# A change to a kernel

A Trainium2 kernel in raw Bass. Each change is traced through the code before it is run; then its result is given, and at the end why.

## The inputs

From the reference program:

~~~python
D_MODEL = 1024
BATCH = 1
SEQ = 512
DEPTH = 2
N_MIXERS = 3
D_FF = 2816
LN_EPS = 1e-5
ALPHA = (2 * DEPTH) ** 0.25
BETA = (8 * DEPTH) ** -0.25
GRID_W = 64
NA_HEADS = 16
NA_HEAD_DIM = D_MODEL // NA_HEADS
NA_ROWS = 8
NA_COLS = 16
NA_QB = 16
HGRN_HEAD_DIM = 128
HGRN_HEADS = D_MODEL // HGRN_HEAD_DIM
HGRN_CHUNK = 64
S5_GROUP_CH = 16
S5_STATE = 64
S5_GROUPS = D_MODEL // S5_GROUP_CH
S5_GROUP_BLOCK = 16
N_NA_LAYERS = (DEPTH + N_MIXERS - 1) // N_MIXERS
N_HGRN_LAYERS = (DEPTH + N_MIXERS - 2) // N_MIXERS
N_S5_LAYERS = (DEPTH + N_MIXERS - 3) // N_MIXERS
kernel_name = 'hybrid_na_hgrn2_s5_macaron_deepnorm_encoder'
_drawn_inputs = setup_inputs
def setup_inputs(seed: int = 0) -> dict:
    key = jax.random.key(seed)
    ks = jax.random.split(key, 24)
    d = D_MODEL
    def nrm(k, shape, s):
        return jax.random.normal(k, shape, jnp.float32) * s
    s5_shape = (N_S5_LAYERS, 2, S5_GROUPS, S5_STATE)
    n_idx = jnp.arange(S5_STATE, dtype=jnp.float32)
    return {
        'x': nrm(ks[0], (BATCH, SEQ, d), 1.0),
        'c': nrm(ks[1], (BATCH, d), 1.0),
        'ada_w': nrm(ks[2], (DEPTH, d, 9 * d), d ** -0.5),
        'ada_b': nrm(ks[3], (DEPTH, 9 * d), 0.01),
        'ln_g': 1.0 + nrm(ks[4], (DEPTH, 3, d), 0.01),
        'ln_b': nrm(ks[5], (DEPTH, 3, d), 0.01),
        'ffn_w_in': nrm(ks[6], (DEPTH, 2, d, 2 * D_FF), d ** -0.5),
        'ffn_w_out': nrm(ks[7], (DEPTH, 2, D_FF, d), BETA * D_FF ** -0.5),
        'na_w_qkv': nrm(ks[8], (N_NA_LAYERS, d, 3 * d), d ** -0.5),
        'na_rpb': nrm(ks[9], (N_NA_LAYERS, NA_HEADS, 2 * NA_ROWS - 1, 2 * NA_COLS - 1), 0.1),
        'na_w_out': nrm(ks[10], (N_NA_LAYERS, d, d), BETA * d ** -0.5),
        'hgrn_w_in': nrm(ks[11], (N_HGRN_LAYERS, d, 5 * d), d ** -0.5),
        'hgrn_lb_logits': nrm(ks[12], (2, DEPTH, d), 0.1),
        'hgrn_norm_g': 1.0 + nrm(ks[13], (N_HGRN_LAYERS, d), 0.01),
        'hgrn_w_out': nrm(ks[14], (N_HGRN_LAYERS, d, d), BETA * d ** -0.5),
        's5_a_re': -0.5 + nrm(ks[15], s5_shape, 0.01),
        's5_a_im': math.pi * n_idx + nrm(ks[16], s5_shape, 0.01),
        's5_log_dt': jax.random.uniform(ks[17], (N_S5_LAYERS, 2, S5_GROUPS), jnp.float32, math.log(1e-3), math.log(1e-1)),
        's5_b_re': nrm(ks[18], (N_S5_LAYERS, S5_GROUPS, S5_STATE, S5_GROUP_CH), (2 * S5_GROUP_CH) ** -0.5),
        's5_b_im': nrm(ks[19], (N_S5_LAYERS, S5_GROUPS, S5_STATE, S5_GROUP_CH), (2 * S5_GROUP_CH) ** -0.5),
        's5_c_re': nrm(ks[20], (N_S5_LAYERS, S5_GROUPS, S5_GROUP_CH, S5_STATE), S5_STATE ** -0.5),
        's5_c_im': nrm(ks[21], (N_S5_LAYERS, S5_GROUPS, S5_GROUP_CH, S5_STATE), S5_STATE ** -0.5),
        's5_d': nrm(ks[22], (N_S5_LAYERS, d), 1.0),
        's5_w_out': nrm(ks[23], (N_S5_LAYERS, d, 2 * d), BETA * d ** -0.5),
    }
def setup_inputs(seed=0):
    import zlib
    import numpy as np
    out = dict(_drawn_inputs(seed))
    spreads = {}
    factors = {'ada_b': 7.337, 'na_rpb': 8.0, 'hgrn_lb_logits': 8.0, 'hgrn_norm_g': 8.0}
    for name, (base, spread) in spreads.items():
        noise = np.random.default_rng([zlib.crc32(name.encode()), seed]).standard_normal(out[name].shape)
        drawn = base * np.exp(spread * noise) if base else spread * noise
        out[name] = jnp.asarray(drawn.astype(out[name].dtype))
    for name, factor in factors.items():
        out[name] = (out[name] * factor).astype(out[name].dtype)
    return out
~~~

## The kernel

This version passes the check below. Parts that the changes do not touch are left out, as marked.

~~~python
from contextlib import ExitStack
import concourse.bass as bass
from concourse import mybir
class Phase:
    def __init__(self, kind, iters, body, kt, ffn=None, layer=None, sub=None, half=None, tile0=0, mixer=None, last=False,
                 per_tile=1, ln=None):
        self.kind, self.iters, self.body, self.kt = kind, iters, body, kt
        self.ffn, self.layer, self.sub, self.half, self.tile0 = ffn, layer, sub, half, tile0
        self.mixer, self.last, self.per_tile, self.ln = mixer, last, per_tile, ln
        self.ada = None
class AdaRide:
    def __init__(self, n, ride0, layer, half0, start=0):
        self.n, self.ride0, self.layer, self.half0, self.start = n, ride0, layer, half0, start
P = 128
# ... lines 15 to 21 left out
T = 512
D = 1024
KT = D // P
# ... lines 25 to 43 left out
HEADS = 8
SCORE_BANK = [[3, 4], [2, 7]]
HG_COL = [2, 3, 1, 0, 4]
HG_BANK = [0, 1, 2, 0, 1]
MIX_OUT_BANK = [[0, 1, 2, 4], [5, 0, 1, 2]]
CH = 64
NCH = T // CH
# ... lines 51 to 53 left out
DVE_CENTRED = 4
# ... lines 55 to 61 left out
class Semaphores:
    def __init__(self, sem):
# ... lines 64 to 66 left out
        self.pair_free = sem("pair_free")
        self.silu_done = sem("silu_done")
        self.g32_done = sem("g32_done")
# ... lines 70 to 76 stand in the diff
        self.zeroed = sem("zeroed")
        self.stat_done = sem("stat_done")
        self.mean_taken = sem("mean_taken")
# ... lines 80 to 137 left out
        self.ev_done = sem("ev_done")
# ... lines 139 to 157 left out
        self.am_ready = sem("am_ready")
# ... lines 159 to 177 left out
def plan_phases():
    phases = []
    def add(**k):
        phases.append(Phase(**k))
    for ffn in range(4):
        layer, sub = ffn // 2, ffn % 2
        for half, pairs in enumerate(HALF_PAIRS):
            add(kind="in", ffn=ffn, layer=layer, sub=sub, half=half, iters=pairs // 2, body=4, kt=KT, tile0=half * HALF_PAIRS[0])
            add(kind="out", ffn=ffn, layer=layer, sub=sub, half=half, iters=KT // 2, body=4, kt=pairs // 2, tile0=half * HALF_PAIRS[0],
                last=half == 1, per_tile=2, ln=[0, 2, 3, 5][ffn])
# ... lines 188 to 193 left out
    half, ride = [4, 0], 0
# ... lines 195 to 201 left out
    for n, ph in enumerate(phases):
        ph.n = n
        ph.u0, ph.p0, ph.y0, ph.t0 = unit, pair, otile, stat
        ph.uses, ph.last_user = list(uses), list(last_user)
# ... lines 206 to 217 left out
def build(nc, x_in, c_in, ada_w, ada_b, ln_g, ln_b, ffn_w_in, ffn_w_out, na_w_qkv, na_rpb, na_w_out,
# ... lines 219 to 221 left out
    with ctx:
# ... lines 223 to 231 left out
        zt = [sb(f"zt{i}", [P, T]) for i in range(2)]
        sq = sb("sq", [P, T])
        zsum = sb("zsum", [P, T])
        qsum = sb("qsum", [P, T])
# ... lines 236 to 329 left out
        ps = ctx.enter_context(nc.psum_tensor("ps", [P, 8, 512], F32))
        S = Semaphores(lambda name: ctx.enter_context(nc.semaphore(name)))
# ... lines 332 to 338 left out
        ada = ada_w.rearrange("l (k p) n -> l k p n", p=P)
        def unit_of(ph, i, s):
            return ph.u0 + ph.body * i + s
        def source(ph, i, s):
# ... lines 343 to 347 left out
            if ph.kind == "hg":
                return whg[0, :, :, HG_COL[s], bass.ds(i * P if HG_COL[s] else i * 2 * HD, P)]
            if ph.ffn is None:
                w = wna if ph.mixer == "na" else whgo
                return w[0, :, :, bass.ds(i * (4 * P) + s * P, P)]
            k0 = ph.tile0 + (s % 2) * ph.kt
            return wout[ph.layer, ph.sub, :, k0:k0 + ph.kt, bass.ds(i * (2 * P) + (s // 2) * P, P)]
        def slot_free(eng, sem, ph, i, s):
            if isinstance(i, int) and i == 0:
                if ph.last_user[s] is not None:
                    eng.wait_ge(sem, ph.last_user[s] + 1)
            else:
# ... lines 360 to 366 stand in the diff
                        convert(ph, i, s)
                        finish(ph, i - 1, s)
                        if ride is not None and ph.ada is not None:
                            ride(ph, i, s)
                    end(ph, i - 1)
                first = 1
                if ph.kind in PIPELINED:
                    steps(1)
                    steps(2)
                    first = 3
                if ph.mixer is not None:
                    steps(1)
                else:
# ... lines 380 to 386 stand in the diff
                        finish(ph, ph.iters - 1, s)
                    if ride is not None and nxt is not None and nxt.ada is not None and nxt.ada.start == 0 and s < 4:
                        ride(nxt, 0, s)
                end(ph, ph.iters - 1)
                after(ph, nxt)
                if nxt is not None and nxt.body == 5:
# ... lines 393 to 398 stand in the diff
        def _(sp):
            def load(ph, i, s):
# ... lines 401 to 404 left out
            def ada_loads(ph, i, s):
                ride = i + ph.ada.ride0
                if not (isinstance(ride, int) and ride == 0):
                    if s == 3:
                        sp.wait_ge(S.acc_out_ready, ride + 2)
                    else:
                        sp.wait_ge(S.ada_step, (ride + 1) * (KT - 1) + 2 * s + 2)
# ... lines 412 to 427 left out
            for k in range(2 * KT):
# ... lines 429 to 432 left out
                two = ada[0, k % KT, :, 0:2 * D].rearrange("p (m h c) -> p m h c", m=2, h=2)
                sp.dma_start(boot[k % 7][:].rearrange("p (m c) -> p m c", m=2), two[:, :, k // KT, :]).then_inc(S.boot_loaded[k % 7], 16)
# ... lines 435 to 444 left out
            sp.dma_start(table[:].rearrange("h r c -> (h r) c").rearrange("(a b) c -> a (b c)", b=2), zsum[:, 0:2 * TAB_C]).then_inc(S.tab_init, 16)
# ... lines 446 to 448 left out
            for n, ph in enumerate(phases):
# ... lines 450 to 459 left out
                nxt = phases[n + 1] if n + 1 < len(phases) else None
# ... lines 461 to 478 left out
        def _(act):
            def convert(ph, i, s):
                act.wait_ge(S.w_loaded[s], lot(ph, i, s))
                slot_free(act, S.unit_done, ph, i, s)
                nc.scalar.activation(w_hi[s][:, 0:ph.kt, :], raw[s][:, 0:ph.kt, :], ACT.Copy).then_inc(S.w_hi_done, 1)
            def finish(ph, i, s):
                if ph.kind == "in" and s % 2 == 1:
                    pair = ph.p0 + s // 2 + i * 2
                    act.wait_ge(S.unit_done, unit_of(ph, i, s) + 1)
                    act.wait_ge(S.pair_free, pair + 1)
                    nc.scalar.activation(s_tmp[s // 2][:], ps[:, s - 1, :], ACT.Silu).then_inc(S.silu_done, 1)
                if ph.kind == "out" and ph.last and s % ph.per_tile == ph.per_tile - 1:
                    j = s // ph.per_tile
# ... lines 492 to 498 stand in the diff
                    if s == 0:
                        act.wait_ge(S.unit_done, unit_of(ph, i, s) + 1)
                        if not (isinstance(i, int) and i == 0):
                            act.wait_ge(S.s_mm, i * 2)
                        nc.scalar.activation(q_sb[:, ::-1, ::-1].rearrange("p c r -> p r c"), ps[:, 0, :].rearrange("p (r c) -> p r c", r=ROWS),
                                             ACT.Copy, scale=HD ** -0.5).then_inc(S.q_ready, 1)
                        if not (isinstance(i, int) and i == 0):
                            keys_turned(i - 1)
                    if s == 2:
                        act.wait_ge(S.unit_done, unit_of(ph, i, s) + 1)
                        if not (isinstance(i, int) and i == 0):
                            act.wait_ge(S.vkey_mm, i)
                        v = ps[:, 2 if isinstance(i, int) and i == 0 else 0, :].rearrange("p (r c) -> p r c", r=ROWS)
                        for cb in range(CB):
                            k0 = KEY_START[cb]
                            ins = nc.scalar.activation(v_win[:, cb], v[:, :, k0:k0 + KW], ACT.Copy)
                        ins.then_inc(S.v_ready, 1)
                        if not (isinstance(i, int) and i == 0):
                            second_turned(i - 1)
                        exponent(i, 0)
                        exponent(i, 1)
                if ph.kind == "hg":
                    hgrn_step(ph, i, s)
            def hgrn_step(ph, i, s):
                later = not (isinstance(i, int) and i == 0)
                bank = ps[:, HG_BANK[s], :]
                if s in (0, 1):
# ... lines 526 to 528 left out
                    nc.scalar.activation(f_sig[s][:], bank, ACT.Sigmoid).then_inc(S.ev_done, 1)
# ... lines 530 to 533 left out
                if s == 2:
# ... lines 535 to 538 left out
                    nc.scalar.activation(v_raw[:], bank, ACT.Copy).then_inc(S.ev_done, 1)
# ... lines 540 to 558 left out
                if s == 4:
# ... lines 560 to 563 left out
                    nc.scalar.activation(gt_sig[:], bank, ACT.Sigmoid).then_inc(S.ev_done, 1)
# ... lines 565 to 579 left out
            def square(j):
                act.wait_ge(S.inter_mm, j * 2 + 2)
                nc.scalar.activation(osq[:], ps[:, 7, :], ACT.Square).then_inc(S.osq_done, 1)
# ... lines 583 to 602 left out
            def end(ph, i):
# ... lines 604 to 606 left out
                if ph.kind == "hg" and isinstance(i, int) and i == ph.iters - 1:
                    for d in range(2):
                        hgrn_keys(i, d)
# ... lines 610 to 623 stand in the diff
                n = ph.ln
                if nxt is not None and nxt.body > 3:
                    convert(nxt, 0, 3)
# ... lines 627 to 651 left out
        def _(dve):
# ... lines 653 to 657 left out
            def convert(ph, i, s):
                dve.wait_ge(S.w_hi_done, unit_of(ph, i, s) + 1)
                nc.vector.tensor_tensor(w_lo[s][:, 0:ph.kt, :], raw[s][:, 0:ph.kt, :], w_hi[s][:, 0:ph.kt, :].bitcast(F32),
                                        ALU.subtract).then_inc(S.w_lo_done, 1)
            def finish(ph, i, s):
                if ph.kind == "in" and s % 2 == 1:
# ... lines 664 to 666 left out
                    nc.vector.tensor_tensor(g32[par][:], s_tmp[par][:], ps[:, s, :], ALU.mult).then_inc(S.pair_free, 1)
                    dve.wait_ge(S.pair_free, pair + 3)
                    nc.vector.tensor_scalar(g_hi[:, bass.ds(i * 2 + par, 1)], g32[par][:], 1.0, None, ALU.mult).then_inc(S.g_hi_done, 1)
                    dve.wait_ge(S.g_hi_done, pair + 1)
                    nc.vector.tensor_tensor(g_lo[:, bass.ds(i * 2 + par, 1)], g32[par][:],
                                            g_hi[:, bass.ds(i * 2 + par, 1)].bitcast(F32), ALU.subtract).then_inc(S.g_ready, 1)
                if ph.kind == "out" and s % ph.per_tile == ph.per_tile - 1:
# ... lines 674 to 676 left out
                    m = M[:, ph.ln, :]
                    bank = MIX_OUT_BANK[i][s] if ph.mixer is not None else 4 + j % 2
                    xo = x[:, bass.ds(tile, 1)]
                    if not ph.last:
                        if ph.ln > 0:
                            dve.wait_ge(S.x_ready, KT * ph.ln)
                        nc.vector.scalar_tensor_tensor(out=xo, in0=ps[:, bank, :], scalar=m[:, bass.ds(tile, 1)], in1=xo,
                                                       op0=ALU.mult, op1=ALU.add).then_inc(S.y_read, 1)
                    else:
                        if ph.ffn is None:
# ... lines 687 to 702 stand in the diff
                        attend_0(i - 1)
                    if s == 1:
                        dve.wait_ge(S.unit_done, unit_of(ph, i, s) + 1)
# ... lines 706 to 709 left out
                            attend_1(i - 1)
                    if s == 2:
                        add_bias(i, 0)
# ... lines 713 to 718 stand in the diff
                dve.wait_ge(S.bias_done, head + 1)
                if not (isinstance(j, int) and j == 0):
                    dve.wait_ge(S.pt_mm, head - 1)
                nc.vector.memset(gate[:, hp:hp + 1], 0.0)
                for cb in range(CB):
                    ins = nc.vector.tensor_tensor_reduce(
                        out=p_sb[hp][:, cb], in0=ps[:, SCORE_BANK[hp][cb // 2], (cb % 2) * KEYS:(cb % 2 + 1) * KEYS],
                        in1=bias[hp][:, VARIANT[cb]], scale=1.0, scalar=NEG, op0=ALU.add, op1=ALU.max,
# ... lines 727 to 729 left out
                nc.vector.tensor_scalar(p_neg[hp][:], p_max[hp][:], -1.0, None, ALU.mult).then_inc(S.neg_done, 1)
# ... lines 731 to 738 left out
            def attended(j):
# ... lines 740 to 743 left out
                nc.vector.tensor_scalar(ona_hi[:, bass.ds(j, 1)], zt[0][:], 1.0, None, ALU.mult).then_inc(S.o_hi_done, 1)
# ... lines 745 to 756 left out
            def end(ph, i):
# ... lines 758 to 767 left out
            def hgrn_step(i, s):
                later = not (isinstance(i, int) and i == 0)
                if s in (0, 1):
                    if later:
# ... lines 772 to 780 stand in the diff
                        states(i - 1, 1)
                if s == 3:
                    for d in range(2):
# ... lines 784 to 786 left out
                        nc.vector.tensor_tensor(kk[d][:], kk[d][:], lg[d][:], ALU.mult).then_inc(S.kk_done, 1)
# ... lines 788 to 791 left out
                    for d in range(2):
                        n = i * 2 + d
                        dve.wait_ge(S.e1_done, n + 1)
                        nc.vector.tensor_tensor(e1[d][:], q_raw[:], e1[d][:], ALU.mult).then_inc(S.qq_done, 1)
                if s == 4 and later:
                    normed(i - 1)
            def forget(i, d):
                n = i * 2 + d
                dve.wait_ge(S.ev_done, i * 5 + d + 1)
                nc.vector.tensor_scalar(f_sig[d][:], f_sig[d][:], lb1[:, d, bass.ds(i, 1)], lb[:, d, bass.ds(i, 1)],
                                        ALU.mult, ALU.add).then_inc(S.f_done, 1)
# ... lines 803 to 805 left out
                nc.vector.tensor_scalar(kk[d][:], f_sig[d][:], -1.0, 1.0, ALU.mult, ALU.add).then_inc(S.k1_done, 1)
            def decay(i, d):
                n = i * 2 + d
                step = 1 - 2 * d
                dve.wait_ge(S.am_zero, 3)
                dve.wait_ge(S.lg_done, n + 1)
                nc.vector.tensor_tensor_scan(out=cum[d][:, ::step], data0=keep[d][:, ::step], data1=lg[d][:, ::step],
                                             initial=0.0, op0=ALU.mult, op1=ALU.add).then_inc(S.cum_done, 1)
                dve.wait_ge(S.cum_done, n + 1)
                b = cum[d][:].rearrange("p (c t) -> p c t", t=CH)
                ref = CH // 2 - d
                last = (CH - 1) * (1 - d)
                nc.vector.tensor_tensor(lg[d][:].rearrange("p (c t) -> p c t", t=CH), b,
                                        b[:, :, ref:ref + 1].to_broadcast([P, NCH, CH]), ALU.subtract).then_inc(S.dd_done, 1)
                lo = 1 - d
                fro = d
                nxt = b[:, lo:lo + NCH - 1, ref:ref + 1].rearrange("p a b -> p (a b)")
                end_ = b[:, fro:fro + NCH - 1, last:last + 1].rearrange("p a b -> p (a b)")
                mine = b[:, fro:fro + NCH - 1, ref:ref + 1].rearrange("p a b -> p (a b)")
                g = gam_t[d][:, lo:lo + NCH - 1]
                if not (isinstance(i, int) and i == 0):
                    dve.wait_ge(S.gam_done, n - 1)
                nc.vector.tensor_tensor(g, end_, mine, ALU.subtract).then_inc(S.gs1_done, 1)
                dve.wait_ge(S.gs1_done, n + 1)
                nc.vector.tensor_tensor(g, g, nxt, ALU.add).then_inc(S.gs2_done, 1)
            def masked(j, d):
# ... lines 832 to 834 left out
                if not (isinstance(j, int) and j == 0):
                    dve.wait_ge(S.inter_mm, j * 2)
# ... lines 837 to 843 stand in the diff
                dve.wait_ge(S.gam_done, n + 1)
                order = list(range(NCH))[::1 - 2 * d]
                for m, ch in enumerate(order[:-1]):
# ... lines 847 to 849 left out
                    else:
                        dve.wait_ge(S.st_done, n * (NCH - 1) + m)
                        nc.vector.scalar_tensor_tensor(out=st[d][:, m], in0=st[d][:, m - 1], scalar=gam[d][:, ch:ch + 1],
                                                       in1=new, op0=ALU.mult, op1=ALU.add).then_inc(S.st_done, 1)
            def normed(j):
                dve.wait_ge(S.hrstd_done, j + 1)
                nc.vector.tensor_tensor(on[:], ps[:, 7, :], q_sig[:], ALU.mult).then_inc(S.n1_done, 1)
                dve.wait_ge(S.n1_done, j + 1)
                dve.wait_ge(S.gs_done, j + 1)
                nc.vector.scalar_tensor_tensor(out=on[:], in0=on[:], scalar=vec[:, 2, bass.ds(j, 1)], in1=gt[:],
                                               op0=ALU.mult, op1=ALU.mult).then_inc(S.n2_done, 1)
                dve.wait_ge(S.n2_done, j + 1)
                nc.vector.tensor_scalar(ohg_hi[:, bass.ds(j, 1)], on[:], 1.0, None, ALU.mult).then_inc(S.hhi_done, 1)
# ... lines 863 to 865 left out
            def ada_steps(slot, k, w, width, arrived):
                dve.wait_ge(*arrived)
                if k == 0:
                    if not (isinstance(slot, int) and slot == 0):
                        dve.wait_ge(S.acc_out_ready, slot)
                    nc.vector.tensor_scalar(acc[:, 0:width], w, c_silu[:, 0:1], None, ALU.mult).then_inc(S.ada_step, 1)
                    return
                dve.wait_ge(S.ada_step, slot * (KT - 1) + k)
                if k < KT - 1:
                    nc.vector.scalar_tensor_tensor(out=acc[:, 0:width], in0=w, scalar=c_silu[:, k:k + 1], in1=acc[:, 0:width],
                                                   op0=ALU.mult, op1=ALU.add).then_inc(S.ada_step, 1)
# ... lines 877 to 879 left out
                nc.vector.scalar_tensor_tensor(out=acc_out[:, 0:width], in0=w, scalar=c_silu[:, k:k + 1], in1=acc[:, 0:width],
                                               op0=ALU.mult, op1=ALU.add).then_inc(S.acc_out_ready, 1)
            def ride_ada(ph, i, s):
                ride = i + ph.ada.ride0
                for k in (2 * s, 2 * s + 1):
                    ada_steps(ride + 2, k, ada_raw[s][:, k % 2, :], HM, (S.ada_loaded[s], ride * 16 + 16))
            def take_mods(ph):
# ... lines 887 to 889 left out
                dve.wait_ge(S.ada_reduced, ph.ada.ride0 + ph.iters + 2)
                nc.vector.tensor_tensor(mods[:, layer].rearrange("p a b -> p (a b)")[:, c0:c1],
                                        ps[:, 7, layer * MODS * KT + c0:layer * MODS * KT + c1], vec[:, layer, c0:c1],
                                        ALU.add).then_inc(S.mods_taken, 1)
                dve.wait_ge(S.mods_taken, ph.ada.n + 1)
# ... lines 895 to 914 left out
            def low_parts(n, k):
                dve.wait_ge(S.h32_done, n * KT + k + 1)
                nc.vector.tensor_tensor(h_lo[:, k, :], h32[k % 2][:], h_hi[:, k, :].bitcast(F32), ALU.subtract).then_inc(S.h_ready, 1)
            def after(ph, nxt):
# ... lines 919 to 939 left out
                def centre(k):
                    nc.vector.tensor_tensor(x[:, k, :], x[:, k, :], ps[:, 6, :], ALU.subtract).then_inc(S.cent_done, 1)
                def normalise(k):
                    if k < DVE_CENTRED:
                        dve.wait_ge(S.cent_done, DVE_CENTRED * n + k + 1)
                    else:
                        dve.wait_ge(S.pool_cent_done, (KT - DVE_CENTRED) * n + k - DVE_CENTRED + 1)
                    nc.vector.tensor_tensor(x[:, k, :], x[:, k, :], ps[:, 7, :], ALU.mult).then_inc(S.norm_done, 1)
                blocks = T // P
                dve.wait_ge(S.stat_done, 2 * n + 1)
                nc.vector.tensor_copy(tok[:, 0], ps[:, 6, 0:blocks]).then_inc(S.mean_taken, 1)
                dve.wait_ge(S.mean_taken, n + 1)
                nc.vector.tensor_tensor(tok[:, 1], tok[:, 0], tok[:, 0], ALU.mult).then_inc(S.tok_done, 1)
                dve.wait_ge(S.tok_done, 2 * n + 1)
                dve.wait_ge(S.stat_done, 2 * n + 2)
                nc.vector.scalar_tensor_tensor(out=tok[:, 2], in0=ps[:, 7, 0:blocks], scalar=EPS, in1=tok[:, 1],
                                               op0=ALU.add, op1=ALU.subtract).then_inc(S.tok_done, 1)
                dve.wait_ge(S.tok_done, 2 * n + 2)
                nc.vector.tensor_scalar(tok[:, 2], tok[:, 2], EPS, None, ALU.max).then_inc(S.var_done, 1)
                dve.wait_ge(S.sd_done, n + 1)
                nc.vector.reciprocal(tok[:, 3], tok[:, 2]).then_inc(S.rstd_done, 1)
# ... lines 961 to 980 stand in the diff
                dve.wait_ge(S.rstd_done, NLN)
                nc.vector.scalar_tensor_tensor(out=tok[:, 1], in0=tok[:, 0], scalar=-1.0, in1=tok[:, 3],
                                               op0=ALU.mult, op1=ALU.mult).then_inc(S.shift_done, 1)
                dve.wait_ge(S.fin_in, 16 * 4)
                for m, h in enumerate(FIN_DVE):
                    dve.wait_ge(S.fin_mm, FIN_TURNED[h])
                    nc.vector.scalar_tensor_tensor(out=out_half(h), in0=ps[:, FIN_BANK[h], :], scalar=tok[:, 0, h // 2:h // 2 + 1],
                                                   in1=last_gain(h), op0=ALU.subtract, op1=ALU.mult).then_inc(S.fin_centred, 1)
                    dve.wait_ge(S.fin_centred, m + 1)
                    nc.vector.scalar_tensor_tensor(out=out_half(h), in0=out_half(h), scalar=tok[:, 3, h // 2:h // 2 + 1],
                                                   in1=last_shift(h), op0=ALU.mult, op1=ALU.add).then_inc(S.fin_ready[h], 1)
                h = FIN_LAST
                dve.wait_ge(S.fin_ready[h], 1)
                nc.vector.tensor_tensor(out_half(h), out_half(h), last_shift(h), ALU.add).then_inc(S.fin_ready[h], 1)
# ... lines 995 to 997 left out
            nc.vector.memset(head_w[:], 1.0 / P).then_inc(S.y_read, 2)
# ... lines 999 to 1010 left out
            nc.vector.tensor_scalar(AG[:], vec[:, 0, 72:120].rearrange("p (a b) -> p a b", b=KT), ALPHA, None, ALU.mult).then_inc(S.lb_act, 1)
# ... lines 1012 to 1027 left out
            for g in range(2, KT):
                boot_step(KT + g)
                if g in (4, 5, 6):
                    low_parts(0, g - 4)
            convert(phases[0], 0, 0)
            boot_columns(1)
            for k in range(3, KT):
                low_parts(0, k)
                if k in (4, 5, 6):
# ... lines 1037 to 1043 stand in the diff
            pool.wait_ge(S.hconst, 1)
            nc.gpsimd.affine_select(out=ident[:], in_=ident[:], compare_op=ALU.not_equal, fill=1.0, base=0,
                                    pattern=[[-1, P]], channel_multiplier=1).then_inc(S.const_done, 1)
            nc.gpsimd.memset(zsum[:], 0.0).then_inc(S.tab_zero, 1)
            def restart_sums(n):
                if n > 0:
                    pool.wait_ge(S.stat_done, 2 * n)
                    if n == 4:
                        pool.wait_ge(S.inter_mm, 2 * HEADS)
                else:
                    pool.wait_ge(S.tab_init, 16)
                nc.gpsimd.memset(zsum[:], 0.0).then_inc(S.zeroed, 1)
                nc.gpsimd.memset(qsum[:], 0.0).then_inc(S.zeroed, 1)
                pool.wait_ge(S.zeroed, 2 * (n + 1))
            def next_residual(n):
                for k in range(KT):
# ... lines 1060 to 1067 stand in the diff
            def add_up(ph, i, j, tiles):
# ... lines 1069 to 1075 stand in the diff
                    pool.wait_ge(S.fin_scaled, m + 1)
                    nc.gpsimd.tensor_tensor(out_half(h), out_half(h), last_gain(h), ALU.mult).then_inc(S.fin_ready[h] if h == FIN_LAST else S.pool_cent_done, 1)
                    if h != FIN_LAST:
                        pool.wait_ge(S.pool_cent_done, (KT - DVE_CENTRED) * (NLN - 1) + m + 1)
                        nc.gpsimd.tensor_tensor(out_half(h), out_half(h), last_shift(h), ALU.add).then_inc(S.fin_ready[h], 1)
# ... lines 1081 to 1090 left out
            def make_mask():
# ... lines 1092 to 1095 left out
                for n, (v, j0, j1, step, chan, base) in enumerate(tests):
                    pool.wait_ge(S.mask_done, n + 1)
                    part = mask[:, v, :, j0:j1]
# ... lines 1099 to 1101 left out
            def hgrn_constants():
# ... lines 1103 to 1106 left out
                for d in range(2):
                    first = (CH - 1) * d
                    nc.gpsimd.memset(keep[d][:].rearrange("p (c t) -> p c t", t=CH)[:, :, first:first + 1], 0.0).then_inc(S.hconst, 1)
                done = 5
                for d in range(2):
# ... lines 1112 to 1118 left out
                    if d == 0:
                        nc.gpsimd.affine_select(out=tri_f[:, CH:P], in_=tri_f[:, CH:P], compare_op=ALU.is_ge, fill=0.0, base=-CH,
                                                pattern=[[0, CH]], channel_multiplier=1).then_inc(S.hconst, 1)
                    else:
                        nc.gpsimd.affine_select(out=tri_f[:, 0:CH], in_=tri_f[:, 0:CH], compare_op=ALU.is_ge, fill=0.0, base=CH - 1,
                                                pattern=[[0, CH]], channel_multiplier=-1).then_inc(S.hconst, 1)
# ... lines 1125 to 1130 left out
            def gates(i):
                later = not (isinstance(i, int) and i == 0)
                pool.wait_ge(S.ev_done, i * 5 + 4)
                nc.gpsimd.tensor_tensor(q_raw[:], q_raw[:], q_sig[:], ALU.mult).then_inc(S.qs_done, 1)
                pool.wait_ge(S.ev_done, i * 5 + 5)
                if later:
                    pool.wait_ge(S.n2_done, i)
                nc.gpsimd.tensor_tensor(gt[:], gt_raw[:], gt_sig[:], ALU.mult).then_inc(S.gs_done, 1)
                for d in range(2):
# ... lines 1140 to 1145 left out
                    part = lambda a: a.rearrange("p (c t) -> p c t", t=CH)[:, lo:lo + NCH - 1]
                    nc.gpsimd.tensor_tensor(part(qg[d][:]), part(e1[d][:]),
                                            gam[d][:, lo:lo + NCH - 1].rearrange("p (a b) -> p a b", b=1).to_broadcast([P, NCH - 1, CH]),
                                            ALU.mult).then_inc(S.qg_done, 1)
            first = True
            for ph in phases:
# ... lines 1152 to 1161 left out
                    with pool.Fori(1, ph.iters) as i:
                        gates(i)
                if ph.kind == "out" and ph.last:
                    if first:
                        restart_sums(0)
                        nc.gpsimd.memset(sq[:], 0.0).then_inc(S.qsum_done, 2)
                        nc.gpsimd.memset(qsum[:], 0.0).then_inc(S.zsum_done, 2)
                        pool.wait_ge(S.zsum_done, 2)
                        first = False
                    else:
                        restart_sums(ph.ln)
                    tiles = ph.body // ph.per_tile
                    with pool.Fori(0, ph.iters - 1) as i:
                        for j in range(tiles):
                            add_up(ph, i, j, tiles)
# ... lines 1177 to 1183 stand in the diff
        @block.tensor
        def _(pe):
            def unit(ph, i, s, bank, hi, lo, first, start, stop, ready=None, at0=0, between=None):
                pe.wait_ge(S.w_lo_done, unit_of(ph, i, s) + 1)
                for k in range(ph.kt):
                    if ready is not None:
                        pe.wait_ge(ready[0], ready[1] + k + 1)
                    if between is not None and k == ph.kt - 2:
                        between(ph)
                    a, b = hi[:, at0 + k, :], lo[:, at0 + k, :]
                    nc.tensor.matmul(ps[:, bank, :], w_hi[s][:, k, :], a, start=start and k == 0, stop=False)
                    nc.tensor.matmul(ps[:, bank, :], w_hi[s][:, k, :], b, start=False, stop=False)
                    ins = nc.tensor.matmul(ps[:, bank, :], w_lo[s][:, k, :], a, start=False, stop=stop and k == ph.kt - 1)
                ins.then_inc(S.unit_done, 1)
            def first_units(ph, banks, n, free=None):
# ... lines 1199 to 1205 stand in the diff
                                pe.wait_ge(S.pair_free, free + s // 2 + 1)
                        for at in range(0 if k == joins else k, k + 1 if k >= joins else 0):
                            nc.tensor.matmul(ps[:, bank, :], w_hi[s][:, at, :], h_hi[:, at, :], start=at == 0, stop=False)
                            nc.tensor.matmul(ps[:, bank, :], w_lo[s][:, at, :], h_hi[:, at, :], start=False, stop=False)
                for s, bank in enumerate(banks):
                    for k in range(KT):
                        if s == 0:
                            pe.wait_ge(S.h_ready, n * KT + k + 1)
                        ins = nc.tensor.matmul(ps[:, bank, :], w_hi[s][:, k, :], h_lo[:, k, :], start=False, stop=k == KT - 1)
                    ins.then_inc(S.unit_done, 1)
            def out_part(ph, s, ks, bank_free=None):
                hi, lo, ready = (ona_hi, ona_lo, S.o_ready) if ph.mixer == "na" else (ohg_hi, ohg_lo, S.ho_ready)
                bank = MIX_OUT_BANK[0][s]
# ... lines 1219 to 1228 left out
            def token_sums(bank, src, first):
                for b in range(T // P):
                    ins = nc.tensor.matmul(ps[:, bank, b:b + 1], src[:, b * P:(b + 1) * P], mean_w[:, 0:1], start=first and b == 0,
                                           stop=not first and b == T // P - 1, skip_group_check=True)
                return ins
# ... lines 1234 to 1238 left out
            def sums_of_seven(ph):
                pe.wait_ge(S.zsum_done, ph.t0 + KT + 1)
                token_sums(6, zsum, True)
                pe.wait_ge(S.qsum_done, ph.t0 + KT + 1)
                token_sums(7, qsum, True)
            def keep_busy(ph, times):
                moving = ona_hi if ph.mixer == "na" else ohg_hi if ph.mixer == "hg" else g_hi
                for _ in range(times):
                    nc.tensor.matmul(ps[:, 3, :], w_hi[0][:, 0, :], moving[:, 0, :], start=True, stop=True)
            def statistics(ph):
# ... lines 1249 to 1255 stand in the diff
                spread(6, 0).then_inc(S.mean_spread, 1)
                keep_busy(ph, 1)
# ... lines 1258 to 1260 left out
            def turned(h, ks):
                for k in ks:
                    kt = (h % 2) * HT + k
                    ins = nc.tensor.transpose(ps[:, FIN_BANK[h], k * P:(k + 1) * P], x[:, kt, (h // 2) * P:(h // 2 + 1) * P], ident[:])
                if ks[-1] == HT - 1:
# ... lines 1266 to 1282 stand in the diff
                turned(5, range(HT))
                pe.wait_ge(S.var_done, n + 1)
# ... lines 1285 to 1292 left out
            def reduce_ada(ph, i):
                pe.wait_ge(S.acc_out_ready, i + ph.ada.ride0 + 3)
                if ph.ada.n > 0:
                    pe.wait_ge(S.mods_taken, ph.ada.n)
# ... lines 1297 to 1358 left out
            def values_by_token(i):
                pe.wait_ge(S.ev_done, i * 5 + 3)
# ... lines 1361 to 1365 left out
            def hgrn(j, part):
                first = isinstance(j, int) and j == 0
                if part in (0, 1):
                    d = part
# ... lines 1370 to 1382 stand in the diff
                        pe.wait_ge(S.kkt_ready, n)
                    elif first:
# ... lines 1385 to 1391 left out
                if part in (1, 2):
                    d = part - 1
# ... lines 1394 to 1404 left out
                if part == 3:
                    if not first:
                        pe.wait_ge(S.n1_done, j)
                    for d in range(2):
                        n = j * 2 + d
                        pe.wait_ge(S.am_ready, n + 1)
# ... lines 1411 to 1441 left out
            for ph in phases:
# ... lines 1443 to 1453 left out
                if ph.kind == "out":
                    hi, lo = (ona_hi, ona_lo) if ph.mixer == "na" else (ohg_hi, ohg_lo) if ph.mixer == "hg" else (g_hi, g_lo)
                    def units(i, between=None):
                        for s in range(4):
# ... lines 1458 to 1463 left out
                            else:
                                if s % ph.per_tile == 0:
                                    pe.wait_ge(S.y_read, i * (4 // ph.per_tile) + (ph.y0 + j + 1))
# ... lines 1467 to 1482 left out
                if ph.kind == "na":
# ... lines 1484 to 1502 left out
                    last, nxt = ph.iters - 1, phases[ph.n + 1]
# ... lines 1504 to 1506 left out
                    attend(last, 1)
                    out_part(nxt, 2, range(0, 6), (S.bias_add, 2 * ph.iters))
                    attend(last, 2)
                    out_part(nxt, 3, range(0, 3), (S.bias_add, 2 * ph.iters))
                    values(last)
                    out_part(nxt, 3, range(3, 6))
                    for k in (6, 7):
                        for s in range(4):
                            out_part(nxt, s, [k])
                if ph.kind == "hg":
                    def proj(i, s):
# ... lines 1518 to 1523 stand in the diff
                        for s in range(5):
                            proj(i, s)
# ... lines 1526 to 1538 left out
                    last, nxt = ph.iters - 1, phases[ph.n + 1]
# ... lines 1540 to 1573 left out
~~~

## The check

Each version is built for the chip and then run in the instruction-level simulator with its race detector on. The run must end, and the outputs must be finite and agree with the reference within bounds. A version can fail by a data race, a semaphore race, a deadlock, NaN or inf, wrong values, a read of memory that it has not written, or a refusal by the build. The simulator fills memory that was never written with NaN and refuses most reads of bytes that still belong to an earlier tile.

## Change 1, to the kernel above

~~~diff
--- before.py
+++ after.py
@@ -70,7 +70,6 @@
         self.g_hi_done = sem("g_hi_done")
         self.g_ready = sem("g_ready")
         self.y_read = sem("y_read")
-        self.x_copied = sem("x_copied")
         self.zsum_done = sem("zsum_done")
         self.sq_done = sem("sq_done")
         self.qsum_done = sem("qsum_done")
@@ -360,7 +359,7 @@
                 eng.wait_ge(sem, unit_of(ph, i, s) - ph.body + 1)
         def lot(ph, i, s):
             return i * 16 + 16 * (ph.uses[s] + 1)
-        def drive(eng, convert, finish, end, after, ride=None):
+        def drive(eng, convert, finish, end, after, ride=None, tail=None):
             for n, ph in enumerate(phases):
                 def steps(i):
                     for s in range(ph.body):
@@ -380,7 +379,9 @@
                     with eng.Fori(first, ph.iters) as i:
                         steps(i)
                 nxt = phases[n + 1] if n + 1 < len(phases) else None
-                for s in range(max(ph.body, 4)):
+                if tail is not None and ph.mixer is not None:
+                    tail(ph, nxt)
+                for s in range(0 if tail is not None and ph.mixer is not None else max(ph.body, 4)):
                     if nxt is not None and s < min(nxt.body, 4) and not (ph.last and s == 3):
                         convert(nxt, 0, s)
                     if s < ph.body:
@@ -393,6 +394,8 @@
                     convert(nxt, 0, 4)
         def ph_h(ph):
             return [0, 2, 3, 5][ph.ffn]
+        def product_bank(j, d):
+            return 4 if d == 0 or isinstance(j, int) and j == HEADS - 1 else 0
         def g_base(ph):
             return phases[ph.n - 1].p0
         @block.sync
@@ -492,7 +495,7 @@
                     tile = i * (ph.body // ph.per_tile) + j
                     act.wait_ge(S.y_read, tile + ph.y0 + 3)
                     act.wait_ge(S.qsum_done, tile + ph.t0 + 2)
-                    nc.scalar.activation(sq[:], zt[j % 2][:], ACT.Square).then_inc(S.sq_done, 1)
+                    nc.scalar.activation(sq[:], x[:, bass.ds(tile, 1)], ACT.Square).then_inc(S.sq_done, 1)
                 if ph.kind == "out" and ph.last and s == 2 and isinstance(i, int) and i == ph.iters - 1:
                     nc.scalar.activation(warm[:], one[:], ACT.Sqrt)
                 if ph.kind == "na":
@@ -610,14 +613,24 @@
                     square(i)
                     root(i, ph.iters)
             def make_h(n):
-                for k in range(KT):
+                def high(k):
                     act.wait_ge(S.norm_done, n * KT + k + 1)
                     nc.scalar.activation(h_hi[:, k, :], x[:, k, :], ACT.Identity, bias=B[:, n, k:k + 1],
                                          scale=A[:, n, k:k + 1]).then_inc(S.h_hi_done, 1)
+                def whole(k):
                     if n * KT + k >= 2:
                         act.wait_ge(S.h_ready, n * KT + k - 1)
                     nc.scalar.activation(h32[k % 2][:], x[:, k, :], ACT.Identity, bias=B[:, n, k:k + 1],
                                          scale=A[:, n, k:k + 1]).then_inc(S.h32_done, 1)
+                high(0)
+                whole(0)
+                high(1)
+                whole(1)
+                high(2)
+                for k in range(3, KT):
+                    high(k)
+                    whole(k - 1)
+                whole(KT - 1)
             def after(ph, nxt):
                 if ph.kind != "out" or not ph.last:
                     return
@@ -687,16 +700,13 @@
                             dve.wait_ge(S.x_ready, KT * ph.ln)
                         else:
                             dve.wait_ge(S.y_read, ph.y0 + 2)
-                        dve.wait_ge(S.zsum_done, tile + ph.t0 + 1)
-                        nc.vector.scalar_tensor_tensor(out=zt[j % 2][:], in0=ps[:, bank, :], scalar=m[:, bass.ds(tile, 1)],
+                        nc.vector.scalar_tensor_tensor(out=xo, in0=ps[:, bank, :], scalar=m[:, bass.ds(tile, 1)],
                                                        in1=xo, op0=ALU.mult, op1=ALU.add).then_inc(S.y_read, 1)
-                        dve.wait_ge(S.y_read, tile + ph.y0 + 3)
-                        nc.vector.tensor_scalar(xo, zt[j % 2][:], 1.0, None, ALU.mult).then_inc(S.x_copied, 1)
-                        if not (isinstance(i, int) and tile == KT - 1):
-                            dve.wait_ge(S.zeroed, 2 * (ph.ln + 1))
-                            dve.wait_ge(S.qsum_done, tile + ph.t0 + 2)
-                            dve.wait_ge(S.sq_done, tile + ph.ln * KT + 1)
-                            nc.vector.tensor_tensor(qsum[:], qsum[:], sq[:], ALU.add).then_inc(S.qsum_done, 1)
+                        if ph.mixer is None:
+                            if not (isinstance(i, int) and tile == KT - 1):
+                                add_square(ph, tile)
+                        elif 1 <= tile < KT - 1:
+                            add_square(ph, tile - 1)
                 if ph.kind == "na":
                     later = not (isinstance(i, int) and i == 0)
                     if s == 0 and later:
@@ -713,6 +723,27 @@
                         add_bias(i, 1)
                 if ph.kind == "hg":
                     hgrn_step(i, s)
+            def add_square(ph, tile):
+                dve.wait_ge(S.zeroed, 2 * (ph.ln + 1))
+                dve.wait_ge(S.qsum_done, tile + ph.t0 + 2)
+                dve.wait_ge(S.sq_done, tile + ph.ln * KT + 1)
+                nc.vector.tensor_tensor(qsum[:], qsum[:], sq[:], ALU.add).then_inc(S.qsum_done, 1)
+            def mixer_tail(ph, nxt):
+                last = ph.iters - 1
+                finish(ph, last, 0)
+                finish(ph, last, 1)
+                convert(nxt, 0, 0)
+                finish(ph, last, 2)
+                add_square(ph, KT - 2)
+                convert(nxt, 0, 1)
+                if nxt.ada is not None:
+                    ride_ada(nxt, 0, 0)
+                    ride_ada(nxt, 0, 1)
+                convert(nxt, 0, 2)
+                if nxt.ada is not None:
+                    ride_ada(nxt, 0, 2)
+                    ride_ada(nxt, 0, 3)
+                finish(ph, last, 3)
             def add_bias(j, hp):
                 head = j * 2 + hp
                 dve.wait_ge(S.s_mm, head + 1)
@@ -772,9 +803,9 @@
                         masked(i - 1, s)
                     forget(i, s)
                 if s == 1:
-                    decay(i, 0)
                     if later:
                         states(i - 1, 0)
+                    decay(i, 0)
                 if s == 2:
                     decay(i, 1)
                     if later:
@@ -837,7 +868,7 @@
                 nc.vector.memset(hold[:, d:d + 1], 0.0)
                 nc.vector.copy_predicated(am[d][:].rearrange("p (a b) -> p a b", b=P),
                                           tri[d][:].rearrange("p (a b) -> p a b", a=1).to_broadcast([P, T // P, P]),
-                                          ps[:, 4, :].rearrange("p (a b) -> p a b", b=P)).then_inc(S.am_ready, 1)
+                                          ps[:, product_bank(j, d), :].rearrange("p (a b) -> p a b", b=P)).then_inc(S.am_ready, 1)
             def states(j, d):
                 n = j * 2 + d
                 dve.wait_ge(S.pp_mm, n + 1)
@@ -961,20 +992,21 @@
                 if n == NLN - 1:
                     finished()
                     return
-                dve.wait_ge(S.x_copied, KT * (n + 1))
+                dve.wait_ge(S.y_read, ph.y0 + KT + 2)
                 dve.wait_ge(S.mean_copied, n + 1)
                 centre(0)
                 dve.wait_ge(S.rstd_spread, n + 1)
                 normalise(0)
-                centre(1)
-                normalise(1)
+                for k in range(1, DVE_CENTRED):
+                    centre(k)
+                    normalise(k)
                 if nxt is not None and nxt.body > 3:
                     convert(nxt, 0, 3)
-                for k in range(2, DVE_CENTRED):
-                    centre(k)
-                for k in range(2, KT):
+                for k in range(DVE_CENTRED, KT):
                     normalise(k)
-                    low_parts(n + 1, k - 2)
+                    low_parts(n + 1, k - DVE_CENTRED)
+                for k in range(KT - DVE_CENTRED, KT - 2):
+                    low_parts(n + 1, k)
                 low_parts(n + 1, KT - 2)
                 low_parts(n + 1, KT - 1)
             def finished():
@@ -1037,7 +1069,7 @@
                     convert(phases[0], 0, k - 3)
             for s in range(4):
                 ride_ada(phases[0], 0, s)
-            drive(dve, convert, finish, end, after, ride_ada)
+            drive(dve, convert, finish, end, after, ride_ada, mixer_tail)
         @block.gpsimd
         def _(pool):
             nc.gpsimd.memset(ident[:], 0.0).then_inc(S.hconst, 1)
@@ -1060,8 +1092,9 @@
                     pool.wait_ge(S.h32_done, (n + 1) * KT + k + 1)
                     nc.gpsimd.tensor_scalar(x[:, k, :], x[:, k, :], AG[:, n, k:k + 1], AB[:, n, k:k + 1],
                                             ALU.mult, ALU.add).then_inc(S.x_ready, 1)
-            def centre(n):
-                pool.wait_ge(S.x_copied, KT * (n + 1))
+            def centre(ph):
+                n = ph.ln
+                pool.wait_ge(S.y_read, ph.y0 + KT + 2)
                 pool.wait_ge(S.mean_copied, n + 1)
                 for k in range(DVE_CENTRED, KT):
                     nc.gpsimd.tensor_tensor(x[:, k, :], x[:, k, :], mean[:], ALU.subtract).then_inc(S.pool_cent_done, 1)
@@ -1069,7 +1102,7 @@
                 tile = i * tiles + j
                 pool.wait_ge(S.y_read, tile + ph.y0 + 3)
                 pool.wait_ge(S.zsum_done, tile + ph.t0 + 2)
-                nc.gpsimd.tensor_tensor(zsum[:], zsum[:], zt[j % 2][:], ALU.add).then_inc(S.zsum_done, 1)
+                nc.gpsimd.tensor_tensor(zsum[:], zsum[:], x[:, bass.ds(tile, 1)], ALU.add).then_inc(S.zsum_done, 1)
             def last_gains():
                 pool.wait_ge(S.fin_in, 16 * 4)
                 for m, h in enumerate(FIN_ACT):
@@ -1177,7 +1210,7 @@
                     for j in range(tiles - 1):
                         add_up(ph, ph.iters - 1, j, tiles)
                     if ph.ln < NLN - 1:
-                        centre(ph.ln)
+                        centre(ph)
                         next_residual(ph.ln)
                     else:
                         last_gains()
@@ -1199,7 +1232,7 @@
                 for k in range(KT):
                     pe.wait_ge(S.h_hi_done, n * KT + k + 1)
                     for s, bank in enumerate(banks):
-                        joins = 1 if s == 3 else 0
+                        joins = 3 if s == 3 else 0
                         if k == joins:
                             pe.wait_ge(S.w_lo_done, ph.u0 + s + 1)
                             if free is not None and s % 2 == 0:
@@ -1249,7 +1282,7 @@
                 n = ph.ln
                 keep_busy(ph, 4)
                 pe.wait_ge(S.y_read, ph.y0 + KT + 2)
-                token_sums(6, zt[1], False).then_inc(S.stat_done, 1)
+                token_sums(6, x[:, KT - 1, :], False).then_inc(S.stat_done, 1)
                 pe.wait_ge(S.sq_done, (n + 1) * KT)
                 token_sums(7, sq, False).then_inc(S.stat_done, 1)
                 pe.wait_ge(S.mean_taken, n + 1)
@@ -1266,17 +1299,17 @@
                     ins.then_inc(S.fin_mm, 1)
             def last_statistics(ph):
                 n = ph.ln
-                pe.wait_ge(S.x_copied, KT * n + KT - 1)
+                pe.wait_ge(S.y_read, ph.y0 + KT + 1)
                 turned(0, range(HT))
                 turned(1, range(HT - 1))
                 turned(2, range(HT))
                 turned(3, range(HT - 1))
                 pe.wait_ge(S.y_read, ph.y0 + KT + 2)
-                token_sums(6, zt[1], False).then_inc(S.stat_done, 1)
+                token_sums(6, x[:, KT - 1, :], False).then_inc(S.stat_done, 1)
                 turned(4, range(HT))
                 pe.wait_ge(S.sq_done, (n + 1) * KT)
                 token_sums(7, sq, False).then_inc(S.stat_done, 1)
-                pe.wait_ge(S.x_copied, KT * n + KT)
+                pe.wait_ge(S.y_read, ph.y0 + KT + 2)
                 turned(1, [HT - 1])
                 turned(3, [HT - 1])
                 pe.wait_ge(S.mean_taken, n + 1)
@@ -1370,13 +1403,18 @@
                     n = j * 2 + d
                     pe.wait_ge(S.kk_done, n + 1)
                     pe.wait_ge(S.qq_done, n + 1)
-                    if part == 1 or not first:
+                    bank = product_bank(j, d)
+                    if bank == 0:
+                        pe.wait_ge(S.ev_done, j * 5 + 6)
+                    elif d == 1:
                         pe.wait_ge(S.am_ready, n)
+                    elif not first:
+                        pe.wait_ge(S.am_ready, n - 1)
                     pe.wait_ge(S.early_done, n + 1)
                     for part_of, keys_of in ((1 - d, kk[d]), (d, kk_early[d])):
                         for b in range(T // P):
                             two = slice(b * P // CH, (b + 1) * P // CH)
-                            a = ps[:, 4, :].rearrange("p (c t) -> p c t", t=CH)[:, two, part_of * (CH // 2):(part_of + 1) * (CH // 2)]
+                            a = ps[:, bank, :].rearrange("p (c t) -> p c t", t=CH)[:, two, part_of * (CH // 2):(part_of + 1) * (CH // 2)]
                             ins = nc.tensor.matmul(a, keys_of[:, b * P:(b + 1) * P], half_of(e1[d], part_of)[:, two, :], start=True, stop=True)
                     ins.then_inc(S.a_mm, 1)
                     if d == 1:
@@ -1518,6 +1556,8 @@
                         u = i * 5 + s
                         if not (isinstance(i, int) and i == 0) or s >= 3:
                             pe.wait_ge(S.ev_done, u - [1, 1, 4, 2, 2][s])
+                        if s == 3 and not (isinstance(i, int) and i == 0):
+                            pe.wait_ge(S.am_ready, i * 2)
                         unit(ph, i, s, HG_BANK[s], h_hi, h_lo, None, True, True,
                              (S.h_ready, 4 * KT) if isinstance(i, int) and i == 0 and s == 0 else None)
                     def head(i):
~~~

### Trace

1. The hunks in order.
 - `x_copied` is removed.
 - `drive` gains `tail`, which replaces the closing `s` loop on DVE for `ph.mixer` phases.
 - `product_bank(j, d)` is new: bank 4 or bank 0.
 - ACT squares `x` instead of `zt`.
 - `make_h` is reordered.
 - DVE `finish` writes `xo` directly; `add_square` and `mixer_tail` are new.
 - `states(i - 1, 0)` goes before `decay(i, 0)`.
 - `masked` reads `product_bank`.
 - `after` waits on `y_read` and moves `normalise`, `convert` and `low_parts`.
 - Pool `centre` and `add_up` use `x` and `y_read`.
 - PE: `joins` becomes 3; the statistics read `x[:, KT-1]`; products go to `bank` with new waits; `proj` s=3 waits `am_ready`.

2. Removal of `x_copied`. Waits are replaced in DVE `after`, pool `centre` and twice in `last_statistics`; the one increment goes. `y_read` starts at y0+2 for a phase (`then_inc(S.y_read, 2)` plus earlier tiles), so tile t completes at y0+3+t. Tile 7 is y0+10 = `ph.y0 + KT + 2`; tile 6 is y0+9 = `ph.y0 + KT + 1`. `turned` on halves without tile 7 needs tiles 0..6, which y0+9 covers; the last k comes after y0+10.

3. In-place use of `x`. New readers are ACT `Square`, pool `zsum` and PE `token_sums(6, x[:, KT - 1, :], ...)`. ACT and pool wait for `tile + ph.y0 + 3`, so the writes are ordered before them. Does centring overwrite `x` while one of them still reads?
 - Pool's adds of x[0..6]: PE waits `zsum_done` t0+9 before the mean sums, and the mean reaches pool and DVE through `mean_taken`, `mean_spread`, `mean_copied`.
 - ACT's square of x[7]: DVE has waited `stat_done` 2n+2, behind `sq_done`. Pool waits only for `mean_copied`, but PE passes `pe.wait_ge(S.sq_done, (n + 1) * KT)` before `mean_taken` and `spread(6, 0).then_inc(S.mean_spread, 1)`. The copy line is left out, but a mean copy needs that spread, so the square finished first.
 - PE's read of x[7]: `stat_done` 2n+1 precedes `mean_taken`, hence the spread too.

4. The dropped DVE wait `zsum_done, tile + ph.t0 + 1` guarded reuse of `zt[j % 2]`. Each tile now has its own x slice, so nothing is reused. Half 0's x writes are ordered by `y_read, ph.y0 + 2`, and mixer x by `x_ready`. The [P,1,T] slice beside [P,T] operands is a mix the old kernel already had with `xo`. `x` is SBUF, legal for pool and for ACT.

5. Squares in a mixer, where i is an int 0 or 1 and tiles are 0..7. Tile 0 adds nothing; tiles 1..6 add squares 0..5; `add_square(ph, KT - 2)` adds square 6; tile 7 adds nothing. That is seven increments, t0+2 to t0+9, matching `sums_of_seven`. ACT's square of tile 1 needs `qsum_done` t0+3, which is add_square(0), issued after tile 1's x write: no cycle. ACT's square 7 needs t0+9, from add_square(6), which precedes tile 7. Closed for tiles 1, 4 and 7.

6. Can `mixer_tail` block? ACT keeps its order: convert 0, finish 4, convert 1, finish 5, convert 2, finish 6. `add_square(KT - 2)` on DVE therefore needs ACT's convert(nxt,0,2), which needs `unit_done` for unit (1,2) and raw[2] loaded. Unit (1,2) needs `w_lo` of (1,2), made in `steps(1)`, and bank 1 freed by tile 1. Neither needs DVE's convert(nxt,0,1). DVE conversions stay 0, 1, 2 and slot 3 stays in `after`, so `w_lo_done` keeps its numbering.

7. The rides. The old code required `nxt.ada.start == 0`; the tail tests only `nxt.ada is not None`. Would a non-zero start after a mixer add a ride? The lines that build `AdaRide` are left out, so this remains unsettled. Rides 0..3 keep their order, and their loads wait for earlier `ada_step` and `acc_out_ready` values, not for tile 7's `y_read`.

8. `make_h` against DVE. ACT: high0, whole0, high1, whole1, high2, high3, whole2, high4, whole3, and so on to high7, whole6, whole7. whole2 needs low(0). DVE: normalise 0..3, convert slot 3, normalise4, low0, n5, low1, n6, low2, n7, low3, then 4, 5, 6, 7. low0 needs whole0, already free to run. low2 needs whole2, which needs high3 (norm 4) and low0. low3 needs whole3 after high4 (norm 5) and low1. low4 needs high5 and low2; low7 needs whole7 and low5. No cycle. Each high(k) precedes whole(k), so pool's residual write to x[k] behind `h32_done` still follows both reads.

9. Slot 3's convert on DVE waits for ACT's convert, printed at the top of ACT's `after` part. PE with joins=3: k=0..2 give empty ranges for s=3, k=3 gives range(0,4), later k gives range(k,k+1). All eight terms occur once and `start` falls at at=0. PE waits there for `w_lo_done` u0+4, which DVE issues after normalise 3 and before needing anything from PE.

10. Bank 0 products. Head j, d=1 goes to bank 0 for j<7 after `ev_done` 5j+6, when ACT has evacuated head j+1's s=0. The next PE writer of bank 0 is proj(j+1,3), which waits `am_ready` 2(j+1), after both masks. For j=0: ev 6, then am_ready 2. For j=3: ev 21, then 8. For j=6: ev 36, then 14. ACT does not read bank 0 in between, and the Trainium skill's PSUM rule about two engines in one bank and quadrant is met by these waits.

11. Bank 4 products. (j,0) waits `am_ready` n-1 = 2j-1, exactly mask (j-1,0). (7,0) waits 13; (7,1) uses bank 4 and waits 15, mask (7,0). PE and DVE call the same function; loop heads i-1 are symbolic and at most 6, while the last head must be the int 7 on both. DVE's final `masked` call and the PE loop lines are left out.

12. Could the new waits stop PE? proj(i,3) needs mask (i-1,1), which needs that product and `inter_mm` 2(i-1). The old hgrn(i-1,1) already waited for mask (i-1,0) with the same `inter_mm` condition. It requires the d=1 product to be issued between proj(i,0) and proj(i,3); that interleaving is left out. DVE's masks at s=0 and s=1 fit it.

13. `states(i-1,0)` before `decay(i,0)`: it needs `pp_mm` and `gam_done` of head i-1, none produced by decay of head i. decay rewrites `gam_t`, `cum` and `lg` under its own waits. Only ACT's unseen order could couple them.

14. Weighing. The riskiest new access is pool centring x[7] while ACT may still square it; PE's `sq_done` wait before `mean_spread` closes it. The bank 0 reuse closes on `ev_done` 5j+6 and `am_ready` 2i. What remains rests on unseen lines: the PE interleave and `start`. The printed lines show no fault, so the forecast is a pass.

Verdict before the run: it passes the check (chance of passing: 80 in 100).

### Result

The version failed with a data race.

~~~text
RaceCondition: Single-core race (core 0)
READ(qsum) without proper synchronization with prior op WRITE(qsum) which is Pool instruction #12, but this READ is only synchronized with Pool instructions through #11.
Prior Instruction I-6562 :  PL Memset out=[dt.float32@qsum_set:[[512, 128], [1, 512]]] mode=Const constant=0  update:S[zsum_done]+=2
Current Instruction I-3955 : DVE TensorTensor wait:S[sq_done]>=R[DVE_tmp_3952] out=[dt.float32@qsum_set:[[512, 128], [1, 512]]] in=[dt.float32@qsum_set:[[512, 128], [1, 512]], dt.float32@sq_set:[[512, 128], [1, 512]]] op=AluOpType.add  update:S[qsum_done]++1
~~~

## Trying a fix

The message names DVE's `qsum` add as the reader and Pool instruction #12, the `qsum` memset that adds 2 to `zsum_done`, as the unordered write; DVE is ordered only through #11. In the first closing phase `restart_sums(0)` clears the sums, then Pool clears `sq` under `qsum_done` and `qsum` again under `zsum_done`. `add_square` waits for `zeroed`, `qsum_done` and `sq_done`, none of which carries that second `qsum` memset. The deleted `dve.wait_ge(S.zsum_done, tile + ph.t0 + 1)` did: in the first phase, likely with `t0` 0, any count of 1 or more needs the memset's 2. Step 4 saw only its `zt` duty. A repair can make the add wait for that count. Placed in `add_square`, it covers loop and mixer callers and leaves the direct `xo` write unheld.

~~~diff
--- before.py
+++ after.py
@@ -726,4 +726,5 @@
             def add_square(ph, tile):
                 dve.wait_ge(S.zeroed, 2 * (ph.ln + 1))
+                dve.wait_ge(S.zsum_done, 2)
                 dve.wait_ge(S.qsum_done, tile + ph.t0 + 2)
                 dve.wait_ge(S.sq_done, tile + ph.ln * KT + 1)
~~~

The count 2 is reached only by the second `qsum` memset, so every add follows it; later phases find it already met. Pool waits for `zsum_done` 2 before its first add, so further increments are ordered after the counted one, and no semaphore race arises. The memset needs nothing from this add, so no deadlock does either. The remaining risk is a fault hidden behind this early one, chiefly the bank 0 interleave on left-out PE lines. Chance of passing: 77 in 100.

The patched version passed the check.

The pass confirms that the added wait ends the reported race, and no later fault showed; it was not run on a chip. The patch cures the fault. It gives up only an overlap of the first add with the clear, which was never allowed; the rest of the change stays. No hunk was tested alone, so the bank 0 interleave and the rides' `start` rest on the whole run. The lines that set `stat`, from which `t0` is taken, are left out, and its zero in the first closing phase is inferred. A wait on the add is not the only repair: the second `qsum` memset repeats the clear in `restart_sums(0)`, so it could be dropped if its increment of 2 were kept on another instruction.

## Why change 1 failed

The rule, from the message and from the Trainium skill's overview, is that engines order only through semaphores: a wait covers the instructions whose increments it needs, whatever buffer it was written for. Before the change the wait on `zsum_done` stood ahead of every tile's write and square add, so it protected `qsum` as well as `zt`.

On a chip, too, none of the remaining waits orders that clear before the add, so a late clear could erase square 0. This was not run.

The trace in hindsight. Step 4 went wrong. It read the dropped `dve.wait_ge(S.zsum_done, tile + ph.t0 + 1)` as guarding only `zt[j % 2]`, and closed because each tile now has its own slice of `x`. It assumed that a wait on `zsum_done` protects only what the sum reads, without listing every instruction that increments that semaphore.

The printed Pool code shows the mismatch of names: the clear of `sq` increments `qsum_done`, and the clear of `qsum` increments `zsum_done`. Setting the three waits left in `add_square` against those increments for tile 0 leaves the second `qsum` clear uncovered.

Step 5 counted `qsum_done` from t0+2 to t0+9, but never asked who supplies the first 2 nor what that increment completes. It also looked only at mixers, while the first normalisation is in a feed-forward phase with `ph.mixer is None`. Step 14 named centring of x[7] as the riskiest access and did not return to the deleted wait. Its statement that the printed lines show no fault was false: the two Pool clears with their increments, the deleted wait and the three waits left in `add_square` are all printed. The patched version adds the missing one there.

To carry over. When a change deletes a semaphore wait, list every increment that could have met it, the setup ones included, and check each buffer those instructions read or write against the waits that remain, starting with the first trip.
